# A change to a kernel

A Trainium2 kernel in Tile. Each change is traced through the code before it is run; then its result is given, and at the end why.

## The inputs

From the reference program:

~~~python
D_MODEL = 1024
BATCH = 1
SEQ = 256
DEPTH = 2
MIX_WIDTH = D_MODEL
POOL_WIDTH = MIX_WIDTH // 2
POOL_WINDOWS = (2, 4, 8, 16)
POOL_GROUPS = len(POOL_WINDOWS)
POOL_GC = POOL_WIDTH // POOL_GROUPS
N_HEADS = 4
QK_NOPE = 128
QK_ROPE = 64
V_HEAD = 128
QK_HEAD = QK_NOPE + QK_ROPE
MLA_WIDTH = N_HEADS * V_HEAD
Q_LORA = 384
KV_LORA = 256
ROPE_THETA = 10000.0
SOFTMAX_SCALE = 1.0 / math.sqrt(QK_HEAD)
Q_BLOCK = 128
IN_COLS = POOL_WIDTH + Q_LORA + KV_LORA + QK_ROPE
D_FF = 2816
N_SUBLAYERS = 3
EPS = 1e-6
DEPTH_2 = 1
D_MIX = D_MODEL
D_SSM = D_MIX // 2
D_ATTN = D_MIX - D_SSM
SSM_GROUP = 16
N_SSM_GROUPS = D_SSM // SSM_GROUP
SSM_STATE = 64
DT_MIN = 1e-3
DT_MAX = 1e-1
HEAD_DIM = 64
N_HEADS_2 = D_ATTN // HEAD_DIM
MOBA_BLOCK = 256
MOBA_TOPK = 3
Q_CHUNK = 16
D_FF_2 = -(-8 * D_MODEL // (3 * 256)) * 256
RMS_EPS = 1e-6
_first_inputs = second_inputs
_narrow_inputs = second_inputs
_drawn_inputs = setup_inputs
def setup_inputs(seed=0):
    out = dict(first_inputs(seed))
    for name, value in second_inputs(seed + 1).items():
        if name != "x":
            out[name + "_2"] = value
    return out
def setup_inputs(seed=0):
    import zlib
    import numpy as np
    out = dict(_drawn_inputs(seed))
    spreads = {}
    factors = {'q_a_norm': 3.371, 'ssm_a_re_2': 2.887}
    for name, (base, spread) in spreads.items():
        noise = np.random.default_rng([zlib.crc32(name.encode()), seed]).standard_normal(out[name].shape)
        drawn = base * np.exp(spread * noise) if base else spread * noise
        out[name] = __import__('jax').numpy.asarray(drawn.astype(out[name].dtype))
    for name, factor in factors.items():
        out[name] = (out[name] * factor).astype(out[name].dtype)
    return out
~~~

## The kernel

This version passes the check below. Parts that the changes do not touch are left out, as marked.

~~~python
import math
from contextlib import ExitStack
import numpy as np
import concourse.bass as bass
import concourse.tile as tile
from concourse import mybir
from concourse._compat import with_exitstack
F32 = mybir.dt.float32
F32R = mybir.dt.float32r
I32 = mybir.dt.int32
AF = mybir.ActivationFunctionType
ALU = mybir.AluOpType
AX = mybir.AxisListType
PSUM = bass.MemoryType.PSUM
P = 128
D = 1024
S = 256
F = 2816
NF = F // P
ND = D // P
EPS = 1e-6
NEG = -1.0e30
WCH = 2048
ROWS = {}
_n = 0
for _name, _r in (
    ("c", 8), ("ffn1_norm", 16), ("mix_norm", 16), ("ffn2_norm", 16), ("pool_scale", 8),
    ("q_a_norm", 6), ("kv_a_norm", 4), ("final_norm", 8), ("g_pre_mix_2", 8), ("b_glu_2", 4),
    ("g_ssm_out_2", 4), ("g_attn_out_2", 4), ("g_post_mix_2", 8), ("g_pre_ffn_2", 8),
# ... lines 30 to 33 left out
NROWS = -(-_n // P) * P
ADA_PARTS = [(0, 1), (0, 0), (0, 2), (0, 4), (0, 3), (0, 5), (0, 7), (0, 6), (0, 8), (1, 1), (1, 0), (1, 2),
             (1, 4), (1, 3), (1, 5), (1, 7), (1, 6), (1, 8)]
C_ID, C_PERM, C_MASK, C_SEL, C_INV, C_SGN, C_CNT = 0, 128, 256, 640, 644, 645, 646
NCONST = C_CNT + 4 * 16
@with_exitstack
def kernel_body(ctx: ExitStack, tc: tile.TileContext, a: dict, out: bass.AP):
    nc = tc.nc
    dve, act, pool, pe, sp = nc.vector, nc.scalar, nc.gpsimd, nc.tensor, nc.sync
    keep = ctx.enter_context(tc.tile_pool(name="keep", bufs=1))
    wraw = ctx.enter_context(tc.tile_pool(name="wraw", bufs=4))
    whi = ctx.enter_context(tc.tile_pool(name="whi", bufs=3))
    wlo = ctx.enter_context(tc.tile_pool(name="wlo", bufs=2))
    tmp = ctx.enter_context(tc.tile_pool(name="tmp", bufs=2))
    sml = ctx.enter_context(tc.tile_pool(name="sml", bufs=2))
    cur = {}
    early = ExitStack()
    cur["pm"] = early.enter_context(tc.tile_pool(name="pm", bufs=2, space=PSUM))
    cur["ps"] = early.enter_context(tc.tile_pool(name="ps", bufs=4, space=PSUM))
    wada = early.enter_context(tc.tile_pool(name="wada", bufs=1))
    def kt(shape, name, dt=F32):
        return keep.tile(shape, dt, name=name, tag=name)
    def big():
        return cur["pm"].tile([P, 2, 512], F32, name="pmt", tag="pmt")
    def bank(tag="pst", bufs=None):
        return cur["ps"].tile([P, 512], F32, name=tag, tag=tag, bufs=bufs)
    def two():
        return cur["ps"].tile([P, 2, S], F32, name="two", tag="two", bufs=3)
    def mm(o, l, r, st, sp_, shared=False):
        pe.matmul(o, l, r, start=st, stop=sp_, skip_group_check=shared)
    def mm3(o, wh, wl, xh, xl, st, sp_, shared=False):
        mm(o, wh, xh, st, False, shared)
        mm(o, wh, xl, False, False, shared)
        mm(o, wl, xh, False, sp_, shared)
# ... lines 68 to 70 left out
    first = setup.enter_context(tc.tile_pool(name="first", bufs=1))
    rows = first.tile([P, NROWS // P, P], F32, name="rows", tag="rows")
    sp.dma_start(rows, a["rows"].rearrange("(b p) c -> p b c", p=P))
    posi = first.tile([P, S], I32, name="posi", tag="posi", bufs=1)
# ... lines 75 to 82 left out
    for b in range(NROWS // P):
        t = bank()
        pe.transpose(t[:, :P], rows[:, b, :], ident)
        act.copy(cols[:, b * P:(b + 1) * P], t[:, :P])
    def col(name, i=0, n=None):
        r0, r = ROWS[name]
        n = r if n is None else n
        return cols[:, r0 + i:r0 + i + n]
    c_act = kt([P, 8], "c_act")
    act.activation(c_act, col("c"), AF.Silu)
    mods = [kt([P, 9, 8], f"mod{l}") for l in range(2)]
    stream = []
    def add_w(src, key):
        stream.append((key, src))
    def add_ada(i):
        for k in range(8):
            stream.append(("ada", i, k))
    ada_state = {}
    def ada_step(e):
        _, g, k = e
        raw = wraw.tile([P, WCH], F32, name="raw", tag="raw")
        sp.dma_start(raw, a["ada_w"][g, k])
        if k == 0:
            ada_state["acc"] = wada.tile([P, WCH], F32, name="adacc", tag="adacc", bufs=1)
# ... lines 107 to 116 left out
        row = wada.tile([P, 512], F32, name="adrow", tag="adrow", bufs=1)
        act.copy(row, pt)
        pc = bank()
        for i in range(4):
            mm(pc[:, 4 * i:4 * i + 4], row[:, i * P:(i + 1) * P], sel4, True, True)
        for gi in range(2):
            l, p = ADA_PARTS[2 * g + gi]
            r0, _ = ROWS["ada_b"]
            bb = cols[:, r0 + l * 72 + p * 8:r0 + l * 72 + p * 8 + 8]
            dve.tensor_tensor(
                out=mods[l][:, p, :].rearrange("p (h i) -> p h i", h=2),
                in0=pc[:, :16].rearrange("p (i s) -> p s i", s=4)[:, 2 * gi:2 * gi + 2, :],
                in1=bb.rearrange("p (h i) -> p h i", h=2), op=ALU.add)
    ready = {}
    state = {"i": 0}
    def pump_one():
        e = stream[state["i"]]
        state["i"] += 1
        if e[0] == "ada":
            ada_step(e)
            return
        key, src = e
        n = 1
        for d_ in src.shape[1:]:
            n *= d_
        raw = wraw.tile([P, WCH], F32, name="raw", tag="raw")
        sp.dma_start(raw[:, :n], src)
        h = whi.tile([P, WCH], F32R, name="whi", tag="whi")
        act.copy(h[:, :n], raw[:, :n])
        lo = wlo.tile([P, WCH], F32R, name="wlo", tag="wlo")
        dve.tensor_tensor(out=lo[:, :n], in0=raw[:, :n], in1=h[:, :n].bitcast(F32), op=ALU.subtract)
        ready[key] = (h, lo)
    AHEAD = 2
    def pump_to(key):
        idx = next(j for j in range(len(stream)) if stream[j][0] == key)
        seen = 0
        tgt = idx + 1
        while tgt < len(stream) and seen < AHEAD:
            if stream[tgt][0] != "ada":
                seen += 1
            tgt += 1
        while state["i"] < tgt:
            pump_one()
    def weight(key, **dims):
        pump_to(key)
        h, lo = ready.pop(key)
        return h, lo
    def mix(wl, al):
        na, nw = len(al), len(wl)
        j = 0
        for i, w in enumerate(wl):
            while j < na and (j * nw) <= i * na:
                stream.append(al[j])
                j += 1
            stream.append(w)
        stream.extend(al[j:])
    def collect(fn, *args):
        k = len(stream)
        fn(*args)
        r = stream[k:]
        del stream[k:]
        return r
    def ffn_gu(tag, w):
        return [((tag, "gu", f), w[f].rearrange("p g k c -> p (g k c)")) for f in range(NF)]
    def ffn_dn(tag, w):
        return [((tag, "dn", d, h), w[d, :, 11 * h:11 * h + 11].rearrange("p f c -> p (f c)"))
                for d in range(ND) for h in range(2)]
    def mix1(l):
        r = [(("m", l, "z", i), a["w_in"][l, i].rearrange("p m k c -> p (m k c)")) for i in range(3)]
        r.append((("m", l, "kv"), a["w_kv_b"][l]))
        r += [(("m", l, "z", i), a["w_in"][l, i].rearrange("p m k c -> p (m k c)")) for i in (3, 4)]
        r += [(("m", l, "q", i), a["w_q_b"][l, i].rearrange("p m k c -> p (m k c)")) for i in range(2)]
        r += [(("m", l, "o", g, i), a["w_out"][l, g, i].rearrange("p m k c -> p (m k c)"))
              for g in range(2) for i in range(2)]
        return r
    add_ada(0)
    ada = [collect(add_ada, i) for i in range(9)]
    mix(ffn_gu("f10", a["ffn1_gu"][0]), ada[1] + ada[2])
    mix(ffn_dn("f10", a["ffn1_dn"][0]), ada[3])
    stream.extend(mix1(0))
    mix(ffn_gu("f20", a["ffn2_gu"][0]), ada[4])
    mix(ffn_dn("f20", a["ffn2_dn"][0]), ada[5])
    mix(ffn_gu("f11", a["ffn1_gu"][1]), ada[6] + ada[7])
    mix(ffn_dn("f11", a["ffn1_dn"][1]), ada[8])
    stream.extend(mix1(1))
    stream.extend(ffn_gu("f21", a["ffn2_gu"][1]))
    stream.extend(ffn_dn("f21", a["ffn2_dn"][1]))
    for i in range(6):
        stream.append((("b", "z", i), a["w_in_2"][i].rearrange("p m k c -> p (m k c)")))
    for i in range(2):
        stream.append((("b", "v", i), a["w_v_2"][:, 4 * i:4 * i + 4].rearrange("p k c -> p (k c)")))
    for g in (1,):
        for i in range(2):
            stream.append((("b", "o", g, i), a["w_out_2"][g, i].rearrange("p m k c -> p (m k c)")))
    stream.append((("b", "glu"), a["w_glu_2"].rearrange("p m k c -> p (m k c)")))
    for i in range(2):
        stream.append((("b", "o", 0, i), a["w_out_2"][0, i].rearrange("p m k c -> p (m k c)")))
    stream.extend(ffn_gu("f3", a["gu_2"]))
    for h in range(2):
        for i in range(6):
            stream.append((("f3", "dn", h, i), a["dn_2"][h, :, 4 * i:min(NF, 4 * i + 4)].rearrange("p f c -> p (f c)")))
    x = kt([P, ND, S], "x")
    mh = kt([P, ND, 258], "mh", F32R)
    ml = kt([P, ND, 258], "ml", F32R)
    pool.memset(mh[:, :, 256:258].bitcast(F32), 0.0)
    pool.memset(ml[:, :, 256:258].bitcast(F32), 0.0)
    def split(hi, lo, src, scale=None):
        if scale is None:
            act.copy(hi, src)
            dve.tensor_tensor(out=lo, in0=src, in1=hi.bitcast(F32), op=ALU.subtract)
        else:
            act.activation(hi, src, AF.Copy, scale=scale)
            dve.scalar_tensor_tensor(out=lo, in0=src, scalar=scale, in1=hi.bitcast(F32),
                                     op0=ALU.mult, op1=ALU.subtract)
    def scaled_gain(name, i, l, part):
        g = sml.tile([P, 8], F32, name="gsc", tag="gsc", bufs=3)
        dve.scalar_tensor_tensor(out=g, in0=mods[l][:, part, :], scalar=1.0, in1=col(name, i, 8),
                                 op0=ALU.add, op1=ALU.mult)
        return g
    def gate_col(l, part, f):
        g = sml.tile([P, 8], F32, name="gate", tag="gate", bufs=3)
        dve.tensor_scalar(out=g, in0=mods[l][:, part, :], scalar1=f, scalar2=None, op0=ALU.mult)
        return g
    def shift_in(l, part):
        act.copy(mh[:, :, 256:257], mods[l][:, part, :].unsqueeze(2))
        dve.tensor_tensor(out=ml[:, :, 256:257], in0=mods[l][:, part, :].unsqueeze(2),
                          in1=mh[:, :, 256:257].bitcast(F32), op=ALU.subtract)
    class SumSq:
        def __init__(self, tag="ssq"):
            self.t = tmp.tile([P, S], F32, name=tag, tag=tag, bufs=2 if tag == "ssq" else 1)
            self.first = True
        def add(self, src, scale=1.0, bias=0.0):
            if self.first:
                act.activation(self.t, src, AF.Square, scale=scale, bias=bias)
                self.first = False
            else:
                q = tmp.tile([P, S], F32, name="sq", tag="sq", bufs=2)
                act.activation(q, src, AF.Square, scale=scale, bias=bias)
                pool.tensor_tensor(out=self.t, in0=self.t, in1=q, op=ALU.add)
        def mean(self, n):
            pt = bank()
            for b in range(2):
                mm(pt[:, b:b + 1], self.t[:, b * P:(b + 1) * P], ones[:, 0:1], True, True)
            v = sml.tile([P, 2], F32, name="msq", tag="msq", bufs=4)
            dve.tensor_scalar(out=v, in0=pt[:, 0:2], scalar1=1.0 / n, scalar2=None, op0=ALU.mult)
            return v
    def rsqrt(v, n=2):
        e = sml.tile([P, n], F32, name="rs_e", tag="rs_e", bufs=4)
        dve.tensor_scalar(out=e, in0=v, scalar1=EPS, scalar2=None, op0=ALU.add)
        u = sml.tile([P, n], F32, name="rs_u", tag="rs_u", bufs=4)
        y = sml.tile([P, n], F32, name="rs_y", tag="rs_y", bufs=6)
        dve.tensor_scalar(out=u.bitcast(I32), in0=e.bitcast(I32), scalar1=1, scalar2=None,
                          op0=ALU.logical_shift_right)
        dve.tensor_scalar(out=y.bitcast(I32), in0=u.bitcast(I32), scalar1=-1.0, scalar2=float(0x5F3759DF),
                          op0=ALU.mult, op1=ALU.add)
        for _ in range(3):
            dve.tensor_tensor(out=u, in0=y, in1=y, op=ALU.mult)
            dve.scalar_tensor_tensor(out=u, in0=u, scalar=-0.5, in1=e, op0=ALU.mult, op1=ALU.mult)
            dve.scalar_tensor_tensor(out=y, in0=u, scalar=1.5, in1=y, op0=ALU.add, op1=ALU.mult)
        return y
    def spread(y):
        dg = tmp.tile([P, S], F32, name="diag", tag="diag", bufs=2)
        for b in range(2):
            dve.tensor_scalar(out=dg[:, b * P:(b + 1) * P], in0=ident, scalar1=y[:, b:b + 1],
                              scalar2=None, op0=ALU.mult)
        pt = bank()
        mm(pt[:, :S], ones, dg, True, True)
        r = tmp.tile([P, S], F32, name="rrep", tag="rrep", bufs=4)
        act.copy(r, pt[:, :S])
        return r
    def over_tokens(r):
        return r.unsqueeze(1).to_broadcast([P, 2, S])
    def ffn_up(tag, r, shifted, gh, gl):
        N = 258 if shifted else 256
        for f in range(NF):
            wh, wl = weight((tag, "gu", f))
            wh = wh.rearrange("p (g k c) -> p g k c", g=2, k=8)
            wl = wl.rearrange("p (g k c) -> p g k c", g=2, k=8)
            pt = big() if shifted else two()
            for g in range(2):
                for k in range(8):
                    mm3(pt[:, g, :N], wh[:, g, k], wl[:, g, k], mh[:, k, :N], ml[:, k, :N],
                        k == 0 and (shifted or g == 0), k == 7, not shifted)
            t = cur["p"].tile([P, 2, S], F32, name="t_gu", tag="t_gu", bufs=2)
            dve.tensor_tensor(out=t, in0=pt[:, :, :S], in1=over_tokens(r), op=ALU.mult)
            sg = tmp.tile([P, S], F32, name="t_s", tag="t_s", bufs=2)
            gg = cur["p"].tile([P, S], F32, name="t_g", tag="t_g", bufs=2)
            if shifted:
                bc = sml.tile([P, 2], F32, name="bc", tag="bc", bufs=3)
                dve.tensor_copy(bc.unsqueeze(2), pt[:, :, 256:257])
                act.activation(sg, t[:, 0], AF.Silu, bias=bc[:, 0:1])
                dve.scalar_tensor_tensor(out=gg, in0=t[:, 1], scalar=bc[:, 1:2], in1=sg,
                                         op0=ALU.add, op1=ALU.mult)
            else:
                act.activation(sg, t[:, 0], AF.Silu)
                dve.tensor_tensor(out=gg, in0=t[:, 1], in1=sg, op=ALU.mult)
            split(gh[:, f], gl[:, f], gg)
    def ffn_down(tag, gh, gl, after):
        for d in range(ND):
            pt = big()
            for h in range(2):
                wh, wl = weight((tag, "dn", d, h))
                for j in range(11):
                    f = 11 * h + j
                    mm3(pt[:, 0, :S], wh[:, j * P:(j + 1) * P], wl[:, j * P:(j + 1) * P],
                        gh[:, f], gl[:, f], f == 0, f == NF - 1)
            after(d, pt[:, 0, :S])
    def residual(gate, gsc, ssq):
        def after(d, pt):
            dve.scalar_tensor_tensor(out=x[:, d], in0=pt, scalar=gate[:, d:d + 1], in1=x[:, d],
                                     op0=ALU.mult, op1=ALU.add)
            ssq.add(x[:, d])
            split(mh[:, d, :S], ml[:, d, :S], x[:, d], gsc[:, d:d + 1])
        return after
    TWO_PI = 2.0 * math.pi
    PI1 = 6.28125
    PI2 = float(np.float32(np.floor((TWO_PI - PI1) * 2.0 ** 21) / 2.0 ** 21))
    PI3 = float(np.float32(TWO_PI - PI1 - PI2))
    MAGIC = 1.5 * 2.0 ** 23
    HALF = float(np.float32(math.pi / 2))
    PIF = 3.1415925
    def sincos(ang, sin_out, cos_out, shape, pool_):
# ... lines 339 to 346 left out
        dve.tensor_scalar(out=r, in0=r, scalar1=PIF, scalar2=-PIF, op0=ALU.min, op1=ALU.max)
        act.activation(sin_out, r, AF.Sin)
        dve.tensor_scalar(out=k, in0=r, scalar1=-1.0, scalar2=None, op0=ALU.mult)
        dve.tensor_tensor(out=k, in0=k, in1=r, op=ALU.max)
        dve.tensor_scalar(out=k, in0=k, scalar1=-1.0, scalar2=HALF, op0=ALU.mult, op1=ALU.add)
        act.activation(cos_out, k, AF.Sin)
    def exp_(dst, src, n, pool_):
        LN2H = 0.693359375
        LN2L = math.log(2.0) - LN2H
        xx, k, r, p_ = pool_([P, n]), pool_([P, n]), pool_([P, n]), pool_([P, n])
        dve.tensor_scalar(out=xx, in0=src, scalar1=-87.0, scalar2=88.0, op0=ALU.max, op1=ALU.min)
        dve.tensor_scalar(out=k, in0=xx, scalar1=1.0 / math.log(2.0), scalar2=None, op0=ALU.mult)
        dve.tensor_scalar(out=k, in0=k, scalar1=MAGIC, scalar2=None, op0=ALU.add)
# ... lines 360 to 371 left out
    xin = first.tile([P, 2, D], F32, name="xin", tag="xin")
    sp.dma_start(xin, a["x"].rearrange("(b p) d -> p b d", p=P))
    for d in range(ND):
        t = bank()
        for b in range(2):
            pe.transpose(t[:, b * P:(b + 1) * P], xin[:, b, d * P:(d + 1) * P], ident)
        act.copy(x[:, d], t[:, :S])
    while state["i"] < 10:
        pump_one()
    gsc = scaled_gain("ffn1_norm", 0, 0, 1)
    for d in range(ND):
        split(mh[:, d, :S], ml[:, d, :S], x[:, d], gsc[:, d:d + 1])
    shift_in(0, 0)
    ssq = SumSq()
    for d in range(ND):
        ssq.add(x[:, d])
    r = spread(rsqrt(ssq.mean(D)))
    cosT = kt([P, S], "cosT")
    sinT = kt([P, S], "sinT")
    def tp(shape):
        return first.tile([P, S], F32, name="ang", tag="ang", bufs=3)
    def rope_tables():
        ang = tp([P, S])
        dve.tensor_copy(ang, posi)
        dve.tensor_scalar(out=ang, in0=ang, scalar1=cst[:, C_INV:C_INV + 1], scalar2=None, op0=ALU.mult)
        sincos(ang, sinT, cosT, [P, S], tp)
        dve.tensor_scalar(out=sinT, in0=sinT, scalar1=cst[:, C_SGN:C_SGN + 1], scalar2=None, op0=ALU.mult)
    LC = 64
# ... lines 400 to 403 left out
    def tt(o, i0, i1, op):
        dve.tensor_tensor(out=o, in0=i0, in1=i1, op=op)
    def ssm_tables():
        gp = first
        def t16(shape=None):
            return gp.tile([P, 16], F32, name="t16", tag="t16", bufs=12)
        def n16(name, bufs=1):
            return gp.tile([P, 16], F32, name=name, tag=name, bufs=bufs)
        are, aim = col("ssm_a_re_2"), col("ssm_a_im_2")
        dt_, ang, ex = n16("dt"), n16("th"), n16("ex")
        exp_(dt_, col("ssm_log_dt_2"), 16, t16)
        tt(ang, aim, dt_, ALU.mult)
        tt(ex, are, dt_, ALU.mult)
# ... lines 417 to 432 left out
        tt(t, lr, aim, ALU.mult)
        tt(ci, ci, t, ALU.subtract)
        tt(ci, ci, den, ALU.mult)
        cw = gp.tile([P, 2, 16, 32], F32, name="cw", tag="cw")
        sp.dma_start(cw, a["ssm_c_2"])
        ctmp = gp.tile([P, 16, 32], F32, name="ctmp", tag="ctmp")
        crb, cib = cr.unsqueeze(2).to_broadcast([P, 16, 32]), ci.unsqueeze(2).to_broadcast([P, 16, 32])
        pool.tensor_tensor(out=c3[:, 0], in0=cw[:, 0], in1=crb, op=ALU.mult)
        pool.tensor_tensor(out=ctmp, in0=cw[:, 1], in1=cib, op=ALU.mult)
        pool.tensor_tensor(out=c3[:, 0], in0=c3[:, 0], in1=ctmp, op=ALU.subtract)
        pool.tensor_scalar(out=c3[:, 1], in0=c3[:, 0], scalar1=-1.0, scalar2=None, op0=ALU.mult)
        pool.tensor_tensor(out=c3[:, 2], in0=cw[:, 0], in1=cib, op=ALU.mult)
# ... lines 445 to 449 left out
        n = 1
        while True:
            u, v = t16(), t16()
            tt(u, cn, cn, ALU.mult)
# ... lines 454 to 464 left out
            for j0 in range(0, 16, jn):
                js = slice(j0, j0 + jn)
                cb = c1[:, js].unsqueeze(2).to_broadcast([P, jn, n])
                sb = s1[:, js].unsqueeze(2).to_broadcast([P, jn, n])
                w1 = tp(None)[:, :jn * n].rearrange("p (j n) -> p j n", j=jn)
                w2 = tp(None)[:, :jn * n].rearrange("p (j n) -> p j n", j=jn)
                pool.tensor_tensor(out=w1, in0=ct[:, js, 0:n], in1=cb, op=ALU.mult)
                pool.tensor_tensor(out=w2, in0=st_[:, js, 0:n], in1=sb, op=ALU.mult)
                pool.tensor_tensor(out=ct[:, js, n:2 * n], in0=w1, in1=w2, op=ALU.subtract)
                w1 = tp(None)[:, :jn * n].rearrange("p (j n) -> p j n", j=jn)
                w2 = tp(None)[:, :jn * n].rearrange("p (j n) -> p j n", j=jn)
# ... lines 476 to 481 left out
            tt(u, s1, s1, ALU.mult)
            tt(cn, cn, u, ALU.subtract)
            tt(sn, c1, s1, ALU.mult)
            dve.tensor_scalar(out=sn, in0=sn, scalar1=2.0, scalar2=None, op0=ALU.mult)
            n *= 2
    def softmax_rows(st, scale, tag):
        sm = cur["p"].tile([P, 384], F32, name="a_sm", tag="a_sm", bufs=2)
        mx = sml.tile([P, 2], F32, name="a_mx", tag="a_mx", bufs=3)
        su = sml.tile([P, 2], F32, name="a_su", tag="a_su", bufs=3)
        blk = ((0, 0, P), (1, P, 384))
        for i, lo, hi in blk:
            dve.tensor_tensor_reduce(out=sm[:, lo:hi], in0=st[:, lo:hi], in1=mask[:, lo:hi], scale=1.0,
                                     scalar=-3.0e38, op0=ALU.add, op1=ALU.max, accum_out=mx[:, i:i + 1])
        dve.tensor_scalar(out=mx, in0=mx, scalar1=-scale, scalar2=None, op0=ALU.mult)
        for i, lo, hi in blk:
            act.activation(sm[:, lo:hi], sm[:, lo:hi], AF.Exp, scale=scale, bias=mx[:, i:i + 1],
                           accum_out=su[:, i:i + 1])
        dve.reciprocal(su, su)
        for i, lo, hi in blk:
            dve.tensor_scalar(out=sm[:, lo:hi], in0=sm[:, lo:hi], scalar1=su[:, i:i + 1], scalar2=None,
                              op0=ALU.mult)
        return sm
    def transposed(sm):
        tpz = bank()
        pe.transpose(tpz[:, 0:128], sm[:, 0:128], ident)
        pe.transpose(tpz[:, 128:256], sm[:, 128:256], ident)
        pe.transpose(tpz[:, 256:384], sm[:, 256:384], ident)
        pt = cur["p"].tile([P, 384], F32, name="a_pt", tag="a_pt", bufs=2)
        act.copy(pt, tpz[:, :384])
        return pt
    def mixer(l, r, gate, gsc, ssq_out):
        with tc.tile_pool(name=f"mx{l}", bufs=1) as mp:
            cur["p"] = mp
            def mt(shape, name, dt=F32, bufs=1):
                return mp.tile(shape, dt, name=name, tag=name, bufs=bufs)
            def ztiles(i):
                wh, wl = weight(("m", l, "z", i))
                wh = wh.rearrange("p (m k c) -> p m k c", m=2, k=8)
                wl = wl.rearrange("p (m k c) -> p m k c", m=2, k=8)
                pt = big()
                for m in range(2):
                    for k in range(8):
                        mm3(pt[:, m, :258], wh[:, m, k], wl[:, m, k], mh[:, k], ml[:, k], k == 0, k == 7)
                bc = sml.tile([P, 2], F32, name="bc", tag="bc", bufs=3)
                dve.tensor_copy(bc.unsqueeze(2), pt[:, :, 256:257])
                t = cur["p"].tile([P, 2, S], F32, name="t_gu", tag="t_gu", bufs=2)
                dve.tensor_tensor(out=t, in0=pt[:, :, :S], in1=over_tokens(r), op=ALU.mult)
                return t, bc
            def latent(src, b, g, hi, lo, sq):
                sq.add(src, bias=b)
                f = cur["p"].tile([P, S], F32, name="lat", tag="lat", bufs=2)
                dve.tensor_scalar(out=f, in0=src, scalar1=b, scalar2=g, op0=ALU.add, op1=ALU.mult)
                split(hi, lo, f)
            kvh, kvl = mt([P, 2, S], "kvh", F32R), mt([P, 2, S], "kvl", F32R)
            qh, ql = mt([P, 3, S], "qh", F32R), mt([P, 3, S], "ql", F32R)
            kvn, qan = col("kv_a_norm", 2 * l, 2), col("q_a_norm", 3 * l, 3)
            t, bc = ztiles(0)
            sq = SumSq("ssk")
# ... lines 540 to 543 left out
            def rope(src, cosr, sinr, dst):
                pt = bank()
                mm(pt[:, :S], perm, src, True, True)
                t1 = cur["p"].tile([P, S], F32, name="rp1", tag="rp1", bufs=2)
                dve.tensor_tensor(out=t1, in0=pt[:, :S], in1=sinr, op=ALU.mult)
                t2 = cur["p"].tile([P, S], F32, name="rp2", tag="rp2", bufs=2)
                pool.tensor_tensor(out=t2, in0=src, in1=cosr, op=ALU.mult)
                pool.tensor_tensor(out=dst, in0=t1, in1=t2, op=ALU.add)
            t, bc = ztiles(1)
            kr = cur["p"].tile([P, S], F32, name="krf", tag="lat", bufs=2)
# ... lines 554 to 561 left out
            qrep = spread(rsqrt(sqq.mean(384)))
            wh, wl = weight(("m", l, "kv"))
            kn = mt([P, 4, S], "kn")
            for m in range(4):
# ... lines 566 to 571 left out
            for b in range(2):
                pt = bank()
                for k in range(2):
# ... lines 575 to 578 left out
                    mm(pt, xh, wl[:, o:o + 512], False, k == 1)
                act.activation(vt[:, b], pt, AF.Copy, scale=kvcol[:, b:b + 1])
            pw = mt([P, 4, P], "pw")
            sp.dma_start(pw, a["pool_w"][l])
            df = mt([P, 4, S], "df")
            for i in range(2):
                t, bc = ztiles(3 + i)
                for j in range(2):
                    g = 2 * i + j
                    u = mt([P, S], "pu", bufs=2)
                    act.activation(u, t[:, j], AF.Identity, bias=bc[:, j:j + 1])
                    run = u
                    for s in range(g + 1):
# ... lines 592 to 599 left out
                    dve.scalar_tensor_tensor(out=df[:, g], in0=run, scalar=1.0 / w, in1=u,
                                             op0=ALU.mult, op1=ALU.subtract)
            qn = mt([P, 4, S], "qn")
            qr = mt([P, 2, S], "qr")
# ... lines 604 to 606 left out
            for i in range(2):
                wh, wl = weight(("m", l, "q", i))
                for m in range(3):
                    mq = 3 * i + m
# ... lines 611 to 616 left out
                    else:
                        qf = cur["p"].tile([P, S], F32, name="lat", tag="lat", bufs=2)
                        act.copy(qf, pt[:, :S])
                        rope(qf, cosq, sinq, qr[:, mq - 4])
            oh, ol = mt([P, 4, S], "oh", F32R), mt([P, 4, S], "ol", F32R)
            scale = 1.0 / math.sqrt(192.0)
            for h in range(4):
                st = bank()
                hp = 64 * (h % 2)
                qq, kk = qr[hp:hp + 64, h // 2], krope[hp:hp + 64]
                mm(st[:, 0:P], qn[:, h, 0:P], kn[:, h, 0:P], True, False)
                mm(st[:, 0:P], qq[:, 0:P], kk[:, 0:P], False, True)
                mm(st[:, P:384], qn[:, h, P:S], kn[:, h], True, False)
                mm(st[:, P:384], qq[:, P:S], kk, False, True)
                pt = transposed(softmax_rows(st, scale, "m"))
                po = bank()
                mm(po[:, :S], vt[:, 0, h * P:(h + 1) * P], pt[:, 0:S], True, False)
                mm(po[:, P:S], vt[:, 1, h * P:(h + 1) * P], pt[:, S:384], False, True)
                split(oh[:, h], ol[:, h], po[:, :S])
            ph, pl = mh[:, 0:4, :S], ml[:, 0:4, :S]
            pt = big().rearrange("p b (h s) -> p (b h) s", h=2)
            for g in range(4):
                mm(pt[:, g], pw[:, g], df[:, g], True, True)
                split(ph[:, g], pl[:, g], pt[:, g], col("pool_scale", 4 * l + g, 1))
            for g, (sh_, sl_) in enumerate(((ph, pl), (oh, ol))):
                after = residual(gate, gsc, ssq_out)
                for i in range(2):
                    wh, wl = weight(("m", l, "o", g, i))
                    for m in range(4):
                        d = 4 * i + m
                        if m % 2 == 0:
                            pb = big()
                        pt = pb[:, m % 2, :S]
                        for k in range(4):
                            o = (m * 4 + k) * P
                            mm3(pt, wh[:, o:o + P], wl[:, o:o + P], sh_[:, k], sl_[:, k], k == 0, k == 3)
                        if g == 0:
                            dve.scalar_tensor_tensor(out=x[:, d], in0=pt, scalar=gate[:, d:d + 1],
                                                     in1=x[:, d], op0=ALU.mult, op1=ALU.add)
                        else:
                            after(d, pt)
    rope_tables()
    ssm_tables()
    setup.close()
    for l in range(2):
        for which in (1, 2):
            tag = f"f{which}{l}"
            with tc.tile_pool(name="g" + tag, bufs=1) as gp:
                cur["p"] = gp
                gh = gp.tile([P, NF, S], F32R, name="gh", tag="gh")
                gl = gp.tile([P, NF, S], F32R, name="gl", tag="gl")
                ffn_up(tag, r, True, gh, gl)
                last = which == 2 and l == 1
                if which == 1:
                    gate, gsc = gate_col(l, 2, 0.5), scaled_gain("mix_norm", 8 * l, l, 4)
                else:
                    gate = gate_col(l, 8, 0.5)
                    if not last:
                        gsc = scaled_gain("ffn1_norm", 8, 1, 1)
                    else:
                        gsc = sml.tile([P, 8], F32, name="gsc", tag="gsc", bufs=3)
                        dve.tensor_tensor(out=gsc, in0=col("final_norm"), in1=col("g_pre_mix_2"), op=ALU.mult)
                ssq = SumSq()
                after = residual(gate, gsc, ssq)
                if last:
                    ssf = SumSq("ssf")
                    base = after
                    def after(d, pt, base=base, ssf=ssf):
                        base(d, pt)
                        ssf.add(x[:, d], scale=col("final_norm", d, 1))
                ffn_down(tag, gh, gl, after)
            if not last:
                shift_in(l if which == 1 else 1, 3 if which == 1 else 0)
                r = spread(rsqrt(ssq.mean(D)))
            if which == 1:
                gate, gsc = gate_col(l, 5, 1.0), scaled_gain("ffn2_norm", 8 * l, l, 7)
                ssq = SumSq()
                mixer(l, r, gate, gsc, ssq)
                shift_in(l, 6)
                r = spread(rsqrt(ssq.mean(D)))
    r1 = rsqrt(ssq.mean(D))
    m2 = ssf.mean(D)
    t = sml.tile([P, 2], F32, name="r1sq", tag="r1sq", bufs=1)
    dve.tensor_tensor(out=t, in0=r1, in1=r1, op=ALU.mult)
    dve.tensor_tensor(out=t, in0=t, in1=m2, op=ALU.mult)
    rrcol = rsqrt(t)
    dve.tensor_tensor(out=rrcol, in0=rrcol, in1=r1, op=ALU.mult)
    rr = spread(rrcol)
    r1rep = spread(r1)
    early.close()
    cur["ps"] = ctx.enter_context(tc.tile_pool(name="ps2", bufs=2, space=PSUM))
    with tc.tile_pool(name="b2", bufs=1) as mp:
        cur["p"] = mp
        def mt(shape, name, dt=F32, bufs=1):
            return mp.tile(shape, dt, name=name, tag=name, bufs=bufs)
        def ztiles2(i):
            wh, wl = weight(("b", "z", i))
            wh = wh.rearrange("p (m k c) -> p m k c", m=2, k=8)
            wl = wl.rearrange("p (m k c) -> p m k c", m=2, k=8)
            pt = two()
            for m in range(2):
                for k in range(8):
                    mm3(pt[:, m], wh[:, m, k], wl[:, m, k], mh[:, k, :S], ml[:, k, :S], m == k == 0, k == 7, True)
            return pt
        u_ = mt([P, 4, S], "u")
        for i in range(2):
            dve.tensor_tensor(out=u_[:, 2 * i:2 * i + 2], in0=ztiles2(i), in1=over_tokens(rr), op=ALU.mult)
        ys = mt([P, 4, S], "ys")
        ysh, ysl = mh[:, 0:4, :S], ml[:, 0:4, :S]
        bw = mt([P, 4, 2, P], "bw")
        sp.dma_start(bw, a["ssm_b_2"])
        NCH = S // LC
        def ssm_tile(jt):
            j0 = slice(4 * jt, 4 * jt + 4)
            v = mt([P, 2, 4, NCH, LC], "v", bufs=2)
            for jj in range(4):
# ... lines 733 to 738 left out
                pb4 = pb.rearrange("p (c h s) -> p c h s", c=2, h=NCH)
                cj = ct[:, j].unsqueeze(1).unsqueeze(1).to_broadcast([P, 2, NCH, LC])
                sj = st_[:, j].unsqueeze(1).unsqueeze(1).to_broadcast([P, 2, NCH, LC])
                p2 = mt([P, 2, NCH, LC], "p2", bufs=2)
                vj = v[:, :, jj]
                dve.tensor_tensor(out=vj, in0=pb4, in1=cj, op=ALU.mult)
                dve.tensor_tensor(out=p2, in0=pb4, in1=sj, op=ALU.mult)
                pool.tensor_tensor(out=vj[:, 0], in0=vj[:, 0], in1=p2[:, 1], op=ALU.add)
                pool.tensor_tensor(out=vj[:, 1], in0=vj[:, 1], in1=p2[:, 0], op=ALU.subtract)
            ini = None
            for h in range(NCH):
# ... lines 750 to 761 left out
                ini = mt([P, 2, 4], "ini", bufs=2)
                tt(ini[:, 0], i1[:, 0], i2[:, 1], ALU.subtract)
                tt(ini[:, 1], i1[:, 1], i2[:, 0], ALU.add)
            po = bank("po", 1)
            for jj in range(4):
                j = 4 * jt + jj
                cj = ct[:, j].unsqueeze(1).unsqueeze(1).to_broadcast([P, 2, NCH, LC])
                sj = st_[:, j].unsqueeze(1).unsqueeze(1).to_broadcast([P, 2, NCH, LC])
                q1 = mt([P, 2, NCH, LC], "q1", bufs=2)
                q2 = mt([P, 2, NCH, LC], "q2", bufs=2)
# ... lines 772 to 777 left out
            yp = mt([P, S], "lat", bufs=2)
            dve.scalar_tensor_tensor(out=yp, in0=u_[:, jt], scalar=col("ssm_d_2", jt, 1), in1=po[:, :S],
                                     op0=ALU.mult, op1=ALU.add)
            act.activation(ys[:, jt], yp, AF.Gelu_apprx_tanh)
        for jt in range(4):
            ssm_tile(jt)
# ... lines 784 to 788 left out
        for i in range(2):
            wh, wl = weight(("b", "v", i))
            for b in range(2):
                for kk in range(4):
                    k = 4 * i + kk
                    xh, xl = mh[:, k, b * P:(b + 1) * P], ml[:, k, b * P:(b + 1) * P]
                    o = kk * 512
                    mm(pv[b].rearrange("p a b -> p (a b)"), xh, wh[:, o:o + 512], k == 0, False)
                    mm(pv[b].rearrange("p a b -> p (a b)"), xl, wh[:, o:o + 512], False, False)
                    mm(pv[b].rearrange("p a b -> p (a b)"), xh, wl[:, o:o + 512], False, k == 7)
        for b in range(2):
            act.activation(vt[:, b], pv[b].rearrange("p a b -> p (a b)"), AF.Copy, scale=rrcol[:, b:b + 1])
        for jt in range(4):
            split(ysh[:, jt], ysl[:, jt], ys[:, jt])
        for d in range(ND):
            dve.scalar_tensor_tensor(out=x[:, d], in0=x[:, d], scalar=col("final_norm", d, 1), in1=r1rep,
                                     op0=ALU.mult, op1=ALU.mult)
        oh, ol = mt([P, 4, S], "oh2", F32R), mt([P, 4, S], "ol2", F32R)
        ssa = SumSq("ssk")
        for hp in range(4):
# ... lines 809 to 821 left out
            ssa.add(po[:, :S])
            split(oh[:, hp], ol[:, hp], po[:, :S], col("g_attn_out_2", hp, 1))
        ra = spread(rsqrt(ssa.mean(512)))
        y = mt([P, 8, S], "qk")
        def out_half(g, sh_, sl_, fin):
            for i in range(2):
                wh, wl = weight(("b", "o", g, i))
                for m in range(4):
                    d = 4 * i + m
                    if m % 2 == 0:
                        pb = two()
                    pt = pb[:, m % 2]
                    for k in range(4):
                        o = (m * 4 + k) * P
                        mm3(pt, wh[:, o:o + P], wl[:, o:o + P], sh_[:, k], sl_[:, k], k == 0 and m % 2 == 0, k == 3, True)
                    fin(d, pt)
        out_half(1, oh, ol, lambda d, pt: dve.tensor_tensor(out=y[:, d], in0=pt, in1=ra, op=ALU.mult))
        wh, wl = weight(("b", "glu"))
        yh, yl = mh[:, 4:8, :S], ml[:, 4:8, :S]
        sss = SumSq("ssk")
        for e in range(4):
# ... lines 843 to 848 left out
            sg = tmp.tile([P, S], F32, name="t_s", tag="t_s", bufs=2)
            act.activation(sg, pt, AF.Sigmoid, bias=col("b_glu_2", e, 1))
            yo = cur["p"].tile([P, S], F32, name="lat", tag="lat", bufs=2)
            dve.tensor_tensor(out=yo, in0=ys[:, e], in1=sg, op=ALU.mult)
            sss.add(yo)
            split(yh[:, e], yl[:, e], yo, col("g_ssm_out_2", e, 1))
        rs = spread(rsqrt(sss.mean(512)))
        ssy = SumSq()
        def fin(d, pt):
            t = cur["p"].tile([P, S], F32, name="lat", tag="lat", bufs=2)
            dve.tensor_tensor(out=t, in0=pt, in1=rs, op=ALU.mult)
            dve.tensor_tensor(out=y[:, d], in0=y[:, d], in1=t, op=ALU.add)
            ssy.add(y[:, d])
        out_half(0, yh, yl, fin)
        rp = spread(rsqrt(ssy.mean(D)))
        ssq = SumSq()
        for d in range(ND):
            t = cur["p"].tile([P, S], F32, name="lat", tag="lat", bufs=2)
            dve.scalar_tensor_tensor(out=t, in0=y[:, d], scalar=col("g_post_mix_2", d, 1), in1=rp,
                                     op0=ALU.mult, op1=ALU.mult)
            dve.tensor_tensor(out=x[:, d], in0=x[:, d], in1=t, op=ALU.add)
            ssq.add(x[:, d])
            split(mh[:, d, :S], ml[:, d, :S], x[:, d], col("g_pre_ffn_2", d, 1))
        r = spread(rsqrt(ssq.mean(D)))
    with tc.tile_pool(name="gf3", bufs=1) as gp:
        cur["p"] = gp
        gh = gp.tile([P, NF, S], F32R, name="gh", tag="gh")
        gl = gp.tile([P, NF, S], F32R, name="gl", tag="gl")
        xt = gp.tile([P, 2, D], F32, name="xt", tag="xt")
        gpost = gp.tile([P, D], F32, name="gpost", tag="gpost")
        sp.dma_start(gpost, a["g_post_ffn_2"].to_broadcast([P, D]))
        ffn_up("f3", r, False, gh, gl)
        for b in range(2):
            for dg in range(2):
                t = bank()
                for i in range(4):
                    d = 4 * dg + i
                    pe.transpose(t[:, i * P:(i + 1) * P], x[:, d, b * P:(b + 1) * P], ident)
                act.copy(xt[:, b, dg * 512:(dg + 1) * 512], t)
        sq4 = sml.tile([P, 2, 2], F32, name="sq4", tag="sq4", bufs=1)
        accs = []
        for h in range(2):
            pt = [bank("pb", 2) if h == 0 else two().rearrange("p a b -> p (a b)") for _ in range(2)]
            accs.append(pt)
            for i in range(6):
                wh, wl = weight(("f3", "dn", h, i))
                for j in range(min(4, NF - 4 * i)):
                    f = 4 * i + j
                    for b in range(2):
                        xh, xl = gh[:, f, b * P:(b + 1) * P], gl[:, f, b * P:(b + 1) * P]
                        o = j * 512
                        mm(pt[b], xh, wh[:, o:o + 512], f == 0, False)
                        mm(pt[b], xl, wh[:, o:o + 512], False, False)
                        mm(pt[b], xh, wl[:, o:o + 512], False, f == NF - 1)
            for b in range(2):
                jk = gp.tile([P, 512], F32, name="jk", tag="t_gu", bufs=2)
                act.activation(jk, pt[b], AF.Square, accum_out=sq4[:, b, h:h + 1])
        ms = sml.tile([P, 2], F32, name="ms", tag="ms", bufs=1)
        dve.tensor_tensor(out=ms, in0=sq4[:, :, 0], in1=sq4[:, :, 1], op=ALU.add)
# ... lines 908 to 910 left out
        for h in range(2):
            hs = slice(h * 512, h * 512 + 512)
            for b in range(2):
                t = gp.tile([P, 512], F32, name="fo", tag="t_gu", bufs=2)
# ... lines 915 to 936 left out
def _tiles(w, order):
    K = w.shape[0]
    w = w[:, order] if order is not None else w
    M = w.shape[1]
    return w.reshape(K // P, P, M // P, P).transpose(2, 1, 0, 3)
def _pairs(t, n):
    m, p, k, c = t.shape
    return np.ascontiguousarray(t.reshape(m // n, n, p, k, c).transpose(0, 2, 1, 3, 4))
def _layout(i):
# ... lines 946 to 957 left out
    aw = i["ada_w"].reshape(2, 8, P, 9, D)
    r["ada_w"] = np.stack([np.concatenate([aw[l, :, :, p] for l, p in ADA_PARTS[2 * g:2 * g + 2]], axis=2)
                           for g in range(9)])
    def gu(g, u):
        return np.ascontiguousarray(np.stack([_tiles(g, None), _tiles(u, None)], axis=2))
    def dn(w):
        return np.ascontiguousarray(_tiles(w, None))
# ... lines 965 to 982 left out
    def wo(w):
        t = _tiles(w, None).reshape(2, 4, P, 2, 4, P)
        return np.ascontiguousarray(t.transpose(3, 0, 2, 1, 4, 5))
# ... lines 986 to 1003 left out
def kernel(**inputs):
    import concourse.bacc as _bacc
    from concourse.bass_utils import run_bass_kernel_spmd as _run
    arrays = _layout({n: np.asarray(v) for n, v in inputs.items()})
    nc = _bacc.Bacc("TRN2", target_bir_lowering=False, num_devices=1)
    aps = {n: nc.dram_tensor(f"in_{n}_dram", v.shape, mybir.dt.from_np(v.dtype), kind="ExternalInput").ap()
           for n, v in arrays.items()}
    out = nc.dram_tensor("out_0_dram", (S, D), F32, kind="ExternalOutput").ap()
    with tile.TileContext(nc, schedule_with_timeline_sim=True) as tc:
        kernel_body(tc, aps, out)
    res = _run(nc, [{f"in_{n}_dram": v for n, v in arrays.items()}], core_ids=[0])
    return res.results[0]["out_0_dram"].reshape(1, S, D)
~~~

## The check

Each version is built for the chip and then run in the instruction-level simulator with its race detector on. The run must end, and the outputs must be finite and agree with the reference within bounds. A version can fail by a data race, a semaphore race, a deadlock, NaN or inf, wrong values, a read of memory that it has not written, or a refusal by the build. The simulator fills memory that was never written with NaN and refuses most reads of bytes that still belong to an earlier tile. Tile gives a tile its slot at its first write; tiles of one tag take their slots in the order in which the code first writes them, while other ready work may be reordered; a deadlock over slots is found when the kernel is built. The race detector takes semaphore waits and drains, with what follows from them, as order. Queue order serves between TensorE's matmuls and transposes, except in the row-tile case below; on another engine it does not order a compute instruction's write after an earlier compute instruction's read, whatever the distance. It also counts as data races, when nothing orders them, two engines on one PSUM bank and 32-partition quadrant, reads included; two matmuls from different row tiles of one tiling mode into one bank and quadrant; and two Pool instructions in which different Q7 cores both read or both write the same 16 partitions, the cores being counted from each operand's start partition. A wait on an engine's compute instruction covers its earlier compute instructions. Most reads of SBUF or PSUM bytes last written under another tensor's name are refused, padding included.

## Change 1, to the kernel above

~~~diff
--- before.py
+++ after.py
@@ -191,14 +191,14 @@
         return r
     add_ada(0)
     ada = [collect(add_ada, i) for i in range(9)]
-    mix(ffn_gu("f10", a["ffn1_gu"][0]), ada[1] + ada[2])
-    mix(ffn_dn("f10", a["ffn1_dn"][0]), ada[3])
-    stream.extend(mix1(0))
+    mix(ffn_gu("f10", a["ffn1_gu"][0]), ada[1])
+    mix(ffn_dn("f10", a["ffn1_dn"][0]), ada[2])
+    mix(mix1(0), ada[3])
     mix(ffn_gu("f20", a["ffn2_gu"][0]), ada[4])
     mix(ffn_dn("f20", a["ffn2_dn"][0]), ada[5])
-    mix(ffn_gu("f11", a["ffn1_gu"][1]), ada[6] + ada[7])
-    mix(ffn_dn("f11", a["ffn1_dn"][1]), ada[8])
-    stream.extend(mix1(1))
+    mix(ffn_gu("f11", a["ffn1_gu"][1]), ada[6])
+    mix(ffn_dn("f11", a["ffn1_dn"][1]), ada[7])
+    mix(mix1(1), ada[8])
     stream.extend(ffn_gu("f21", a["ffn2_gu"][1]))
     stream.extend(ffn_dn("f21", a["ffn2_dn"][1]))
     for i in range(6):
@@ -220,10 +220,10 @@
     ml = kt([P, ND, 258], "ml", F32R)
     pool.memset(mh[:, :, 256:258].bitcast(F32), 0.0)
     pool.memset(ml[:, :, 256:258].bitcast(F32), 0.0)
-    def split(hi, lo, src, scale=None):
+    def split(hi, lo, src, scale=None, eng=None):
         if scale is None:
             act.copy(hi, src)
-            dve.tensor_tensor(out=lo, in0=src, in1=hi.bitcast(F32), op=ALU.subtract)
+            (eng or dve).tensor_tensor(out=lo, in0=src, in1=hi.bitcast(F32), op=ALU.subtract)
         else:
             act.activation(hi, src, AF.Copy, scale=scale)
             dve.scalar_tensor_tensor(out=lo, in0=src, scalar=scale, in1=hi.bitcast(F32),
@@ -310,7 +310,7 @@
             else:
                 act.activation(sg, t[:, 0], AF.Silu)
                 dve.tensor_tensor(out=gg, in0=t[:, 1], in1=sg, op=ALU.mult)
-            split(gh[:, f], gl[:, f], gg)
+            split(gh[:, f], gl[:, f], gg, eng=pool)
     def ffn_down(tag, gh, gl, after):
         for d in range(ND):
             pt = big()
~~~

### Trace

**Step 1. The hunks.**
- Hunk 1, the stream order. ada[2] moves from the "f10" gate/up weights to the "f10" down weights. ada[3] moves from the "f10" down weights into `mix1(0)`. ada[7] moves from the "f11" gate/up weights to the "f11" down weights, and ada[8] into `mix1(1)`. It touches the order of `raw`, `whi`, `wlo`, `adacc` and `adrow` tiles, the `pst` banks that `ada_step` takes, and the moment at which `mods[l]` parts are written.
- Hunk 2, `split` gains `eng=None`, used only in the unscaled branch for the low part.
- Hunk 3, `ffn_up` passes `eng=pool`, so `gl[:, f]` is written by Pool from `gg` and `gh[:, f]`.

**Step 2. Which parts each group writes.** `ada_step` writes `mods[l][:, p, :]` for `ADA_PARTS[2 * g + gi]`. The groups are: 0: (0,1),(0,0); 1: (0,2),(0,4); 2: (0,3),(0,5); 3: (0,7),(0,6); 4: (0,8),(1,1); 5: (1,0),(1,2); 6: (1,4),(1,3); 7: (1,5),(1,7); 8: (1,6),(1,8). Lines 107 to 116 of `ada_step` are left out. Each group has eight entries, k = 0 to 7, and `acc` is taken at k == 0, so a group's values are an accumulation over eight loads.

**Step 3. Group 1 in the "f10" gate/up stream.** `mix` has nw = 22 and na = 8. Entry j goes in once `j * 22 <= i * 8`: j = 0 at i = 0, j = 1 at i = 3, j = 4 at i = 11, j = 7 at i = 20. All eight stand before weight 20. After `ffn_up`, the code reads `gate_col(0, 2, 0.5)` and `scaled_gain("mix_norm", 0, 0, 4)`, which are parts 2 and 4. Both are in group 1, so these reads come after their writes.

**Step 4. Group 2 in the "f10" down stream.** Here nw = 16 and na = 8, so entry j goes in at i = 2j: k = 0 before weight 0, k = 3 before weight 6, k = 7 before weight 14. `ffn_down` pumps through weight 15. Then `shift_in(l if which == 1 else 1, 3 if which == 1 else 0)` reads part (0,3), and `gate_col(l, 5, 1.0)` reads (0,5). Group 2 is complete by then, which settles both.

**Step 5. Is (0,7) written before its first read?** The read is in the driver loop, ahead of the mixer call: `gate, gsc = gate_col(l, 5, 1.0), scaled_gain("ffn2_norm", 8 * l, l, 7)`, then `mixer(l, r, gate, gsc, ssq)`. `scaled_gain` issues `in0=mods[l][:, part, :]` with l = 0, part = 7. Group 3 writes that part, and it now stands in `mix(mix1(0), ada[3])`.

`mix1(0)` has 3 + 1 + 2 + 2 + 4 = 12 entries. With nw = 12 and na = 8 the condition is `j * 12 <= i * 8`: k = 0 before entry 0, k = 1 before entry 2, k = 2 before entry 3, k = 4 before entry 6, k = 7 before entry 11.

How far has the pump gone at the read? The last call before it is `weight(("f10", "dn", 7, 1))`. `pump_to` sets tgt = idx + 1 and walks on until seen is 2: ("ada", 3, 0) does not count, z 0 gives 1, z 1 gives 2, and the walk stops. So exactly one of group 3's eight entries, k = 0, has been issued. `shift_in`, `ssq.mean`, `rsqrt`, `spread` and `gate_col` contain no pump. The entry k = 7 is issued only inside `mixer`, near the end of its weights.

**Step 6. Could anything else have filled those bytes?** `mods` comes from `kt([P, 9, 8], f"mod{l}")`, in the `keep` pool with bufs=1 and its own tag. No memset of it is printed, and its printed writer is the `dve.tensor_tensor` in `ada_step`. Groups 0, 1 and 2 wrote parts 1, 0, 2, 4, 3 and 5 of `mods[0]`, not 7. Even if the hidden lines let the k = 0 trip go through to the write, the value would be a partial sum. With the accumulation finishing at k = 7, part 7 is unwritten.

Does Tile's dependency tracking move the read behind the later write? No. The read is traced first, so the later write becomes a write after read and is held behind it. The order is therefore fixed the wrong way round on every schedule.

In the old stream, ada[3] lay in the "f10" down weights and ended before weight 14, ahead of this read.

**Step 7. What the read does.** `gsc` = (mods + 1) * gain takes the bytes of part 7, which hold the NaN fill. In the mixer, `residual` would feed it to `split(mh[:, d, :S], ml[:, d, :S], x[:, d], gsc[:, d:d + 1])`, so "f20" would work on NaN throughout. The bytes belong to no earlier tile; the fault is a read of never-written memory.

**Step 8. The remaining groups.** Part (0,6) is read by `shift_in(l, 6)` after the mixer, when group 3 is complete. Group 4, in "f20" gate/up, gives (0,8) and (1,1), read after `ffn_up`. Group 5, in "f20" down, gives (1,0), read after `ffn_down`, and (1,2), read later. Group 6, in "f11" gate/up, gives (1,4), read after it, and (1,3). Group 7, in "f11" down, gives (1,5) and (1,7) before mixer 1. Group 8, in `mix1(1)`, gives (1,6), read after mixer 1, and (1,8), read after "f21" gate/up. Layer 1 holds, because (1,7) shares a group with (1,5). In layer 0, (0,7) is paired with (0,6) instead.

**Step 9. Slots with ada inside the mixer.** `raw` has four slots, and an ada entry uses one without taking `whi` or `wlo`. The lookahead still counts two weights, so at most three are ready in `whi`. That matches bufs=3. `wlo` has two slots: the third `lo` waits for the oldest one's matmuls, which need only operands already issued ahead, the same count as before. The mixer's `weight` calls precede its `bank()` calls in the printed loops, so no printed cycle over `pst` forms.

**Step 10. Pool as the engine for `gl`.** `gg`, `gh` and `gl` are all in SBUF. The Trainium skill bars GpSimd from PSUM only, and no operand is there: `gg` is a tile of `cur["p"]`. All three operands start at partition 0, so each Q7 core stays on its own 16 partitions. Tile adds the waits from ACT's `gh`, from DVE's `gg` and towards TensorE's reads of `gl`. The F32R output on Pool is new, since the printed Pool arithmetic writes F32. The Trainium skill does not say that it is refused, and nothing printed refuses it.

**Step 11. Weighing.** The certain fault is the read of `mods[0][:, 7, :]` before group 3's write, present on every schedule. The F32R output on Pool is only a small possibility of a refusal. NaN downstream is the consequence of the same read. The forecast is that the version will fail at the unwritten read by `scaled_gain("ffn2_norm", 0, 0, 7)`.

Verdict before the run: it reads memory that it has not written, or goes out of bounds (chance of passing: 3 in 100).

### Result

The version read memory that it had not written, or went out of bounds.

~~~text
RuntimeError: Attempt to read data for sbuf tensor mod0_105 (id: 12) accessed memory that's uninitialized
~~~

## Trying a fix

Steps 5 to 7 found this fault: `mod0_105`, id 12, is `mods[0]`, tagged `mod0`. The repair must issue the gain's read after group 3's last entry; building it at `g == 1` inside `mixer` does so and keeps the new stream order.

~~~diff
--- before.py
+++ after.py
@@ -510,5 +510,5 @@
         act.copy(pt, tpz[:, :384])
         return pt
-    def mixer(l, r, gate, gsc, ssq_out):
+    def mixer(l, r, gate, ssq_out):
         with tc.tile_pool(name=f"mx{l}", bufs=1) as mp:
             cur["p"] = mp
@@ -640,5 +640,6 @@
                 split(ph[:, g], pl[:, g], pt[:, g], col("pool_scale", 4 * l + g, 1))
             for g, (sh_, sl_) in enumerate(((ph, pl), (oh, ol))):
-                after = residual(gate, gsc, ssq_out)
+                if g == 1:
+                    after = residual(gate, scaled_gain("ffn2_norm", 8 * l, l, 7), ssq_out)
                 for i in range(2):
                     wh, wl = weight(("m", l, "o", g, i))
@@ -690,7 +691,7 @@
                 r = spread(rsqrt(ssq.mean(D)))
             if which == 1:
-                gate, gsc = gate_col(l, 5, 1.0), scaled_gain("ffn2_norm", 8 * l, l, 7)
+                gate = gate_col(l, 5, 1.0)
                 ssq = SumSq()
-                mixer(l, r, gate, gsc, ssq)
+                mixer(l, r, gate, ssq)
                 shift_in(l, 6)
                 r = spread(rsqrt(ssq.mean(D)))
~~~

The weight call for entry 9, ("m", 0, "o", 0, 1), pumps through entry 11 and thus past k = 7, so part 7 is written before `g == 1` builds the gain. The gain's first use follows there, and no tile is added to `gsc`. The other parts keep their order. A left-out use of `gsc` in `mixer`, or a fault of the Pool F32R write hidden so far, remains a small risk. Chance of passing: 88 in 100.

The patched version passed the check.

The pass confirms that reading part 7 at `g == 1` cures the fault; the new stream order and `eng=pool` stay, though no run tested them apart, nor was the patched version run on a chip. The gain's issue ahead of the mixer is given up, in layer 1 too, where (1,7) was already written in time. Putting `ada[3]` back into the "f10" down stream would be another repair (not run), at the cost of part of the change.

## Why change 1 failed

The rule is Tile's: program order fixes the producer, and Tile holds a later write behind an earlier read instead of making the read wait for it. Before the change, `mix(ffn_dn("f10", a["ffn1_dn"][0]), ada[3])` protected the read. On a chip the read would not wait either: the "f20" input would be scaled by a gain made from whatever those bytes held (not run).

The trace in hindsight. The forecast was right. Step 5 decided it, by counting how far the pump had gone at the read; recounted, its insertion points and those of steps 3 and 4 hold, as do the group pairs of step 2. The patched version keeps the new stream order and `eng=pool`, so its pass settles the two open doubts of steps 9 and 10 for the build and the simulator: slots with ada entries inside the mixer, and an F32R output on Pool. Step 6 leaned on the left-out lines of `ada_step`, but covered both cases; step 9 judged only printed loops, and the word of step 10 that the printed Pool arithmetic writes F32 rests, for `c3` and `ct`, on left-out lines. The NaN downstream in steps 7 and 11 was never reached, since the simulator refused the read itself.

To carry over. When work is moved later in a prefetch stream, list every reader of what it produces and recount, with the lookahead, which entries have been issued at each read; parts paired in one group can have different first reads.
